# A change to a kernel

A Trainium2 kernel in Tile for eight cores. Each change is traced through the code before it is run; then its result is given, and at the end why.

## The inputs

From the reference program:

~~~python
D_MODEL = 2048
BATCH = 1
SEQ = 256
DEPTH = 2
MLA_HEADS = 8
MLA_Q_LORA = 512
MLA_KV_LORA = 512
MLA_NOPE = 128
MLA_ROPE = 64
MLA_V = 128
MLA_QK = MLA_NOPE + MLA_ROPE
MLSTM_HEADS = 4
MLSTM_DK = 128
MLSTM_DV = 256
MLSTM_CHUNK = 128
CONV_WIDTH = 4
FORGET_BIAS = 3.0
DIL_HEADS = 16
DIL_HEAD_DIM = 128
DIL_PATTERNS = ((128, 1), (512, 4), (2048, 16))
DIL_BLOCK = 128
Q_BLOCK = 128
D_FF = 4 * D_MODEL
ROPE_THETA = 10000.0
NORM_EPS = 1e-6
N_EVEN = (DEPTH + 1) // 2
N_ODD = DEPTH // 2
EVEN_SPLIT_SIZES = (MLA_Q_LORA, MLA_KV_LORA, MLA_ROPE, 2 * MLSTM_HEADS * MLSTM_DK,
                    MLSTM_HEADS * MLSTM_DV, MLSTM_HEADS, MLSTM_HEADS, MLSTM_HEADS * MLSTM_DV)
EVEN_IN = sum(EVEN_SPLIT_SIZES)
EVEN_MIX = MLA_HEADS * MLA_V + MLSTM_HEADS * MLSTM_DV
ODD_MIX = DIL_HEADS * DIL_HEAD_DIM
kernel_name = 'hybrid_mla_mlstm_dilated_trunk'
_drawn_inputs = setup_float32
def setup_float32(seed: int = 0) -> dict:
    key = jax.random.key(0)
    ks = jax.random.split(key, 18)
    f32 = jnp.float32
    res = (2 * DEPTH) ** -0.5
    def dense(k, shape, fan_in, gain=1.0):
        return jax.random.normal(k, shape, f32) * (gain * fan_in ** -0.5)
    def norm_gain(k, shape):
        return 1.0 + 0.05 * jax.random.normal(k, shape, f32)
    return {
        'x': jax.random.normal(ks[0], (BATCH, SEQ, D_MODEL), f32),
        'norm_mix': norm_gain(ks[1], (DEPTH, D_MODEL)),
        'norm_mlp': norm_gain(ks[2], (DEPTH, D_MODEL)),
        'ev_w_in': dense(ks[3], (N_EVEN, D_MODEL, EVEN_IN), D_MODEL),
        'mla_q_norm': norm_gain(ks[4], (N_EVEN, MLA_Q_LORA)),
        'mla_w_uq': dense(ks[5], (N_EVEN, MLA_Q_LORA, MLA_HEADS * MLA_QK), MLA_Q_LORA),
        'mla_kv_norm': norm_gain(ks[6], (N_EVEN, MLA_KV_LORA)),
        'mla_w_ukv': dense(ks[7], (N_EVEN, MLA_KV_LORA, MLA_HEADS * (MLA_NOPE + MLA_V)), MLA_KV_LORA),
        'mlstm_conv_w': dense(ks[8], (N_EVEN, CONV_WIDTH, 2 * MLSTM_HEADS * MLSTM_DK), CONV_WIDTH),
        'mlstm_conv_b': 0.01 * jax.random.normal(ks[9], (N_EVEN, 2 * MLSTM_HEADS * MLSTM_DK), f32),
        'mlstm_b_i': 0.1 * jax.random.normal(ks[10], (N_EVEN, MLSTM_HEADS), f32),
        'mlstm_b_f': FORGET_BIAS + 0.1 * jax.random.normal(ks[11], (N_EVEN, MLSTM_HEADS), f32),
        'ev_w_out': dense(ks[12], (N_EVEN, EVEN_MIX, D_MODEL), EVEN_MIX, res),
        'od_w_qkv': dense(ks[13], (N_ODD, D_MODEL, 3 * ODD_MIX), D_MODEL),
        'od_w_out': dense(ks[14], (N_ODD, ODD_MIX, D_MODEL), ODD_MIX, res),
        'mlp_w1': dense(ks[15], (DEPTH, D_MODEL, D_FF), D_MODEL),
        'mlp_w2': dense(ks[16], (DEPTH, D_FF, D_MODEL), D_FF, res),
        'norm_final': norm_gain(ks[17], (D_MODEL,)),
    }
def setup_float32(seed=0):
    import zlib
    import numpy as np
    out = dict(_drawn_inputs(seed))
    spreads = {}
    factors = {'norm_mix': 4.209,
     'mla_q_norm': 8.0,
     'mla_kv_norm': 8.0,
     'mlstm_conv_b': 200.0,
     'mlstm_b_i': 24.712,
     'mlstm_b_f': 64.0}
    for name, (base, spread) in spreads.items():
        noise = np.random.default_rng([zlib.crc32(name.encode()), seed]).standard_normal(out[name].shape)
        drawn = base * np.exp(spread * noise) if base else spread * noise
        out[name] = __import__('jax').numpy.asarray(drawn.astype(out[name].dtype))
    for name, factor in factors.items():
        out[name] = (out[name] * factor).astype(out[name].dtype)
    return out
def setup_inputs():
    return {k: jnp.asarray(v).astype(jnp.bfloat16) for k, v in setup_float32(0).items()}
~~~

## The kernel

This version passes the check below. Parts that the changes do not touch are left out, as marked.

~~~python
import numpy as np
import concourse.bass as bass
from concourse import mybir
BF = mybir.dt.bfloat16
F32 = mybir.dt.float32
F32R = mybir.dt.float32r
AF = mybir.ActivationFunctionType
OP = mybir.AluOpType
AX = mybir.AxisListType
GROUPS = [list(range(8))]
EPS = 1e-6
NEG = -1e30
def input_shard_spec():
    ax = ("core_a", "core_b", "hbm")
    return {
        "mla_w_uq": (None, None, ax),
        "mla_w_ukv": (None, None, ax),
        "ev_w_out": (None, None, ax),
        "od_w_out": (None, None, ax),
        "mlp_w1": (None, None, ax),
        "mlp_w2": (None, ax, None),
    }
def _tables():
    pos = np.arange(256, dtype=np.float32)
    def cs(d):
        half = d // 2
        inv = 10000.0 ** (-np.arange(half, dtype=np.float32) * 2.0 / d)
        ang = pos[:, None] * inv[None, :].astype(np.float32)
        return np.cos(ang), np.sin(ang)
# ... lines 30 to 43 left out
    def lg(c):
        return np.where(c > 0, np.log(np.maximum(c, 1e-9)) * sc, NEG)
# ... lines 46 to 48 left out
    def __init__(self, srcs):
        self.srcs, self.chunks, self.ids, self.arrival, self.uses = srcs, [], [], None, 2
    def tile(self, k, o, n=128):
        return self.chunks[k // 8][:, (k % 8) * 256 + o:(k % 8) * 256 + o + n]
class Plan:
    def __init__(self, slots):
        self.now, self.cost, self.dma = 11.0, 0.0, 10.0
        self.slots, self.count, self.free = slots, 0, set()
        self.procs, self.events, self.loads, self.emit_load = [], {}, [], None
    def spawn(self, gen, prio):
        self.procs.append([gen, self.now, prio, None])
    def fire(self, name):
        self.events[name] = self.now + self.cost
    def release(self, ids):
        self.free.update(ids)
    def used(self, w):
        w.uses -= 1
        if w.uses == 0:
            self.release(w.ids)
    def pump(self):
        while self.loads:
            w = self.loads[0]
            n = len(w.srcs)
            if any(i >= 0 and i not in self.free for i in range(self.count - self.slots, self.count - self.slots + n)):
                return
            w.ids = list(range(self.count, self.count + n))
            self.count += n
            self.emit_load(w)
            self.dma = max(self.dma, self.now) + 1.6 * n
            w.arrival = self.dma + 2.0
            self.loads.pop(0)
    def _ready(self, p):
        need = p[3]
        if need is None:
            return p[1]
        if isinstance(need, Weights):
            return None if need.arrival is None else max(p[1], need.arrival)
        if all(e in self.events for e in need):
            return max([p[1]] + [self.events[e] for e in need])
        return None
# ... lines 89 to 106 left out
def kernel(tc, ins, outs):
    nc = tc.nc
    SYNC = mybir.DependencyInfo(mybir.DependencyClass.Sync, mybir.DependencyReason.DATA)
# ... lines 110 to 114 left out
    with ExitStack() as es:
# ... lines 116 to 119 left out
        plan = Plan(24)
        recent = []
        def wdma(o, i, cost=1.5):
            ins_ = nc.sync.dma_start(out=o, in_=i)
            acc_ = 0.0
            for prev, c_ in reversed(recent):
                if acc_ >= 2.4:
                    tc.add_manual_dep(ins_.ins, prev.ins.name, SYNC, reason="pace weight loads")
                    break
                acc_ += c_
            recent.append((ins_, cost))
            return ins_
        def chunk():
            return wp.tile([128, 2048], BF, name="wch", tag="wch", bufs=plan.slots)
# ... lines 134 to 137 left out
        pv_ = nc.vector.partition_id()
# ... lines 139 to 141 left out
        def wcols(off, n):
            return win[:, bass.ds(off, n)].rearrange("(k p) n -> p k n", p=128)
        def k16(t):
            return t[:].rearrange("p (k n) -> p k n", k=16)
        def rows(ap):
            return ap.rearrange("o (k p) -> (o k) p", p=128)
        xn = [chunk() for h in range(2)]
        wA_ = [chunk() for _ in range(5)]
        wA = [k16(t) for t in wA_]
        G0 = cst.tile([24, 128], BF, name="G0")
        G = cst.tile([18, 128], BF, name="G")
        wkg = cst.tile([128, 16, 72], BF, name="wkg")
        T = cst.tile([128, 640], F32, name="T")
        wuq = cst.tile([128, 4, 192], BF, name="wuq")
        wukv = cst.tile([128, 4, 256], BF, name="wukv")
        xs = cst.tile([128, 2, 256], BF, name="xs")
        bif = cst.tile([128, 8], BF, name="bif")
# ... lines 159 to 162 left out
        wact = cst.tile([128, 1], F32, name="wact")
        wz = cst.tile([128, 512], BF, name="wz")
        nc.vector.memset(wz[:], 0.0)
        nc.scalar.activation(wact[:], wz[:, 0:1], AF.Exp)
        wdma(wA[0], wcols(pid * 128, 128), 2.9)
        wdma(xn[1][:], x[128:256, :])
        wdma(wkg[:, :, 0:64], win[:, 1024:1088].rearrange("(k p) n -> p k n", p=128), 1.4)
        wdma(wkg[:, :, 64:72], win[:, 3136:3144].rearrange("(k p) n -> p k n", p=128), 0.9)
        nc.scalar.dma_start(out=G[8:12, :], in_=ins["mlstm_conv_w"][0, :, bass.ds(pa_ // 2 * 128, 128)])
        nc.scalar.dma_start(out=G[12:16, :], in_=ins["mlstm_conv_w"][0, :, bass.ds(pa_ // 2 * 128 + 512, 128)])
        nc.scalar.dma_start(out=G[16:17, :], in_=ins["mlstm_conv_b"][0:1, bass.ds(pa_ // 2 * 128, 128)])
        nc.scalar.dma_start(out=G[17:18, :], in_=ins["mlstm_conv_b"][0:1, bass.ds(pa_ // 2 * 128 + 512, 128)])
        wdma(wuq[:], ins["mla_w_uq"][0].rearrange("(k p) n -> p k n", p=128), 1.1)
        wdma(wukv[:], ins["mla_w_ukv"][0].rearrange("(k p) n -> p k n", p=128), 0.8)
        wdma(T[:, 0:128], tab[:, 0:128], 0.2)
        wdma(wA[1], wcols(hd * 128 + 1088, 128), 2.9)
        wdma(wA[2], wcols(hd * 128 + 1600, 128), 2.9)
        wdma(wA[4], wcols(pid * 128 + 2112, 128), 2.9)
        wdma(wA[3], wcols(pid * 128 + 3144, 128), 2.9)
        wdma(xs[:], x[:, c256].rearrange("(h t) n -> t h n", t=128), 0.4)
        wdma(T[:, 128:640], tab[:, 128:640], 0.8)
        hT = [k16(chunk()) for h in range(2)]
        plan.count = 9
        plan.dma = 35.0
        def emit_load(w):
            for src in w.srcs:
                t = chunk()
                for j in range(2):
                    wdma(t[:, j * 1024:(j + 1) * 1024].rearrange("p (k n) -> p k n", k=4),
                         src[j * 512:(j + 1) * 512, :].rearrange("(k p) n -> p k n", p=128), 0.8)
                w.chunks.append(t)
        plan.emit_load = emit_load
        def load_cols(src):
            w = Weights([src[i * 1024:(i + 1) * 1024, :] for i in range(src.shape[0] // 1024)])
            plan.loads.append(w)
            return w
        wo0 = load_cols(ins["ev_w_out"][0])
        w1 = [load_cols(ins["mlp_w1"][0][:, j * 256:(j + 1) * 256]) for j in range(4)]
        w2 = [load_cols(ins["mlp_w2"][0][:, j * 256:(j + 1) * 256]) for j in range(8)]
        wq = [load_cols(ins["od_w_qkv"][0][:, bass.ds(pid * 256 + t * 2048, 256)]) for t in range(3)]
        wo1 = load_cols(ins["od_w_out"][0])
        w1b = [load_cols(ins["mlp_w1"][1][:, j * 256:(j + 1) * 256]) for j in range(4)]
        w2b = [load_cols(ins["mlp_w2"][1][:, j * 256:(j + 1) * 256]) for j in range(8)]
        idf = cst.tile([128, 128], F32, name="idf")
        nc.gpsimd.memset(idf[:], 0.0)
        nc.gpsimd.affine_select(out=idf[:], in_=idf[:], compare_op=OP.not_equal, fill=1.0, base=0,
                                pattern=[[-1, 128]], channel_multiplier=1)
        nc.gpsimd.dma_start(out=G[0:2, :], in_=rows(ins["norm_mlp"][0:1, c256g]))
        nc.gpsimd.dma_start(out=G[2:4, :], in_=rows(ins["norm_mix"][1:2, c256g]))
        nc.gpsimd.dma_start(out=G[4:6, :], in_=rows(ins["norm_mlp"][1:2, c256g]))
        nc.gpsimd.dma_start(out=G[6:8, :], in_=ins["norm_final"][c256g].rearrange("(k p) -> k p", p=128))
        nc.gpsimd.dma_start(out=bif[:, 0:4], in_=ins["mlstm_b_i"][0:1, :].to_broadcast([128, 4]))
        nc.gpsimd.dma_start(out=bif[:, 4:8], in_=ins["mlstm_b_f"][0:1, :].to_broadcast([128, 4]))
        idb = cst.tile([128, 128], BF, name="idb")
        nc.vector.tensor_copy(idb[:], idf[:])
        mhalf = cst.tile([128, 2], F32, name="mhalf")
        nc.vector.memset(mhalf[:], -0.5)
        onesf = cst.tile([128, 1], F32, name="onesf")
        nc.vector.memset(onesf[:], 1.0)
        onesb = cst.tile([128, 1], BF, name="onesb")
        nc.vector.memset(onesb[:], 1.0)
        nones = cst.tile([128, 128], F32, name="nones")
        nc.gpsimd.memset(nones[:], -1.0)
        ntriu = cst.tile([128, 128], F32, name="ntriu")
        nc.gpsimd.affine_select(out=ntriu[:], in_=nones[:], compare_op=OP.is_ge, fill=0.0, base=0,
                                pattern=[[1, 128]], channel_multiplier=-1)
        masks = cst.tile([128, 384], BF, name="masks")
        nc.gpsimd.memset(masks[:, 0:128], 0.0)
        nc.gpsimd.affine_select(out=masks[:, 0:128], in_=masks[:, 0:128], compare_op=OP.is_ge, fill=NEG, base=0,
                                pattern=[[-1, 128]], channel_multiplier=1)
        mcaus, moff, mdiag = masks[:, 0:128], masks[:, 128:256], masks[:, 256:384]
        def mla_tab(h):
            return T[:, h * 64:h * 64 + 32], T[:, h * 64 + 32:h * 64 + 64]
        def dil_tab(h):
            return T[:, 128 + h * 128:192 + h * 128], T[:, 192 + h * 128:256 + h * 128]
        def mm(o, lhsT, rhs, start, stop):
            plan.cost += rhs.shape[-1] * 0.52e-3 + {BF: 0.0, F32R: 0.06}.get(rhs.dtype, rhs.shape[-1] * 0.52e-3 + 0.1)
            return nc.tensor.matmul(o, lhsT=lhsT, rhs=rhs, start=start, stop=stop)
        def transpose(o, i, ident):
            plan.cost += i.shape[0] * 0.6e-3
            return nc.tensor.transpose(o, i, ident)
        def acc(name):
            return pp.tile([128, 512], F32, name=name, tag="acc")
        def tps(name):
            return pp.tile([128, 512], F32, name=name, tag="tps")
        def tpsb(name):
            return pp.tile([128, 1024], BF, name=name, tag="tps")
        def col(name, n=1, dt=F32, bufs=4):
            return act.tile([128, n], dt, name=name, tag=name, bufs=bufs)
        wps = tps("warm")
        for i in range(7):
            mm(wps[:], lhsT=wz[:, 0:128], rhs=wz[:], start=True, stop=True)
        g = cst.tile([128, 42], F32, name="g")
        gps = tpsb("gps")
        nc.tensor.transpose(gps[:, 0:24], G0[:], idb[0:24, 0:24])
        nc.vector.tensor_copy(g[:, 0:24], gps[:, 0:24])
        gq = cst.tile([128, 1], F32, name="gq")
        nc.vector.tensor_copy(gq[:], g[:, bass.ds(pv_ + 16, 1)])
        def late_gains():
            gps = tpsb("gps")
            nc.tensor.transpose(gps[:, 0:18], G[:], idb[0:18, 0:18])
            nc.vector.tensor_copy(g[:, 24:42], gps[:, 0:18])
        biff = cst.tile([128, 2], F32, name="biff")
        def late_bias():
            nc.vector.tensor_copy(biff[:], bif[:].rearrange("p (a h) -> p a h", a=2)[:, :, bass.ds(pv_ // 2, 1)].rearrange("p a o -> p (a o)"))
        def rsqrt_mean(dst, ssq, n):
            nc.vector.tensor_scalar(out=dst, in0=ssq, scalar1=1.0 / n, scalar2=EPS, op0=OP.mult, op1=OP.add)
            nc.gpsimd.tensor_tensor(out=dst, in0=dst, in1=mhalf[:, 0:dst.shape[1]], op=OP.pow)
        def bcast_row(c, name):
            ps = tps("bcps")
            mm(ps[:, 0:128], lhsT=c.to_broadcast([128, 128]), rhs=idf[:], start=True, stop=True)
            r = act.tile([128, 128], F32, name=name, tag=name)
            nc.scalar.copy(r[:], ps[:, 0:128])
            return r
        def bc(ap, shape):
            return ap.unsqueeze(1).to_broadcast(shape)
        def exchange(h, dst, src, gather=True):
            if dst.dtype == BF:
                dst, src = dst.bitcast(F32), src.bitcast(F32)
            with tc.collective(replica_groups=GROUPS, shared_outs=[dst], sems=1, stream=f"h{h}") as cc:
                (s,) = cc.sems
                if gather:
                    cc.remote_dma_broadcast_einops(dst, src, remote_sem=s, repeat="R p f -> S p R f")
                else:
                    cc.remote_dma_broadcast_einops(dst, src, remote_sem=s, rearrange="R p S f -> S p R f")
                cc.wait_inc(s, 16, acquire=[dst])
        def ev_tile(h, n):
            return act.tile([128, 8, n], BF, name=f"ev{h}", tag=f"ev{h}", bufs=2)
        def mine_tile(h, n):
            return act.tile([128, n], BF, name=f"mine{h}", tag=f"mine{h}", bufs=2)
        def stat_into(mine, n, sqs):
            ps = tps("stps")
            for i, sq in enumerate(sqs):
                mm(ps[:, 0:1], lhsT=sq, rhs=onesb[:], start=i == 0, stop=i == len(sqs) - 1)
            nc.vector.tensor_copy(mine[:, n:n + 2].bitcast(F32), ps[:, 0:1])
        def stats_of(ev, n):
            return ev[:, :, n:n + 2].bitcast(F32).rearrange("p r o -> p (r o)")
        r2_, krr, rs0, rsb0, evc, kr_nat, lo_ = {}, {}, {}, {}, {}, {}, {}
        qkraw = cst.tile([128, 2, 3 + 256], F32R, name="qkraw")
        nc.vector.memset(qkraw[:, :, 0:3].bitcast(F32), 0.0)
        dcw = cst.tile([128, 8, 128], F32R, name="dcw")
        wuqr = cst.tile([128, 4, 192], F32R, name="wuqr")
        wukvr = cst.tile([128, 4, 256], F32R, name="wukvr")
        lfs = cst.tile([128, 2], F32, name="lfs")
        lft = cst.tile([128, 2, 2], F32, name="lft")
        gts = cst.tile([128, 2, 2], F32, name="gts")
        kTm = cst.tile([128, 256], BF, name="kTm")
        vm = cst.tile([128, 2, 128], BF, name="vm")
        og, qTm, rhsA = {}, {}, {}
        qkT_, qkrT_ = {}, {}
        va = cst.tile([128, 2, 128], BF, name="va")
        kTd = cst.tile([128, 2, 256], BF, name="kTd")
        vd = cst.tile([128, 2, 256], BF, name="vd")
        minem, xres = {}, {}
        def do_in(h):
            lo = act.tile([128, 16, 128], BF, name="lo", tag=f"mp{h}", bufs=1)
            t = hT[h]
            lo_[h] = lo
            for i in range(2):
                ps = tpsb("xtp")
                for k in range(8):
                    transpose(ps[:, k * 128:(k + 1) * 128], xn[h][:, (8 * i + k) * 128:(8 * i + k + 1) * 128], idb[:])
                tr = act.tile([128, 8, 128], F32, name="tr", tag="tr")
                s_ = slice(8 * i, 8 * i + 8)
                nc.vector.tensor_tensor(out=tr[:], in0=ps[:].rearrange("p (k t) -> p k t", k=8),
                                        in1=g[:, s_].unsqueeze(2).to_broadcast([128, 8, 128]), op=OP.mult)
                nc.scalar.copy(t[:, s_, :], tr[:])
                (nc.gpsimd if i == 0 else nc.vector).tensor_tensor(out=lo[:, s_, :], in0=tr[:], in1=t[:, s_, :], op=OP.subtract)
        def do_c(h):
            ps1 = acc("ps1")
            for i, src in enumerate((hT[h], lo_[h])):
                for k in range(16):
                    mm(ps1[:, 0:128], lhsT=wA[0][:, k], rhs=src[:, k], start=i == 0 and k == 0, stop=i == 1 and k == 15)
            mine = act.tile([128, 130], F32R, name=f"minec{h}", tag=f"minec{h}", bufs=1)
            sq = act.tile([128, 128], F32, name="sqc", tag="dg")
            nc.scalar.activation(sq[:], ps1[:, 0:128], AF.Square)
            nc.vector.tensor_scalar(out=mine[:, 0:128], in0=ps1[:, 0:128], scalar1=gq[:], scalar2=None, op0=OP.mult)
            sps = tps("stps")
            mm(sps[:, 0:1], lhsT=sq[:], rhs=onesf[:], start=True, stop=True)
            nc.vector.tensor_copy(mine[:, 128:130], sps[:, 0:1].to_broadcast([128, 2]))
            ev = act.tile([128, 8, 130], F32R, name=f"evc{h}", tag=f"ev{h}", bufs=2)
            exchange(h, ev[:], mine[:])
            evc[h] = ev
            plan.fire(f"c{h}")
        def do_stat(h):
            ssq = col("ssq")
            sqx = act.tile([128, 2048], BF, name="sqj", tag="tr")
            nc.scalar.activation(sqx[:], xn[h][:], AF.Square, accum_out=ssq[:])
            rs = col("rs0")
            rsqrt_mean(rs[:], ssq[:], 2048.0)
            rs0[h] = rs
            r2 = col("r2")
            nc.vector.tensor_scalar(out=r2[:], in0=rs[:], scalar1=rs[:], scalar2=1.0 / 512.0, op0=OP.mult, op1=OP.mult)
            r2_[h] = r2
        def do_kg(h):
            ps2 = tps("gkr")
            for i, src in enumerate((hT[h], lo_[h])):
                for k in range(16):
                    mm(ps2[:, 0:72], lhsT=src[:, k], rhs=wkg[:, k], start=i == 0 and k == 0, stop=i == 1 and k == 15)
            nc.vector.scalar_tensor_tensor(
                out=gts[:, :, h:h + 1],
                in0=ps2[:, 64:72].rearrange("p (a n) -> p a n", a=2)[:, :, bass.ds(pv_ // 2, 1)],
                scalar=rs0[h][:], in1=biff[:].unsqueeze(2), op0=OP.mult, op1=OP.add)
            kr = act.tile([128, 64], F32, name="kr", tag="kr")
            nc.vector.tensor_scalar(out=kr[:], in0=ps2[:, 0:64], scalar1=rs0[h][:], scalar2=None, op0=OP.mult)
            kr2 = kr[:].rearrange("p (a n) -> p a n", a=2)
            cos, sin = mla_tab(h)
            ka = act.tile([128, 2, 32], F32, name="ka", tag="ra")
            kb = act.tile([128, 2, 32], F32, name="kb", tag="rb")
            ko = act.tile([128, 64], F32, name="ko", tag="ko")
            nc.vector.tensor_tensor(out=ka[:], in0=kr2, in1=bc(cos, [128, 2, 32]), op=OP.mult)
            nc.vector.tensor_tensor(out=kb[:], in0=kr2, in1=bc(sin, [128, 2, 32]), op=OP.mult)
            nc.vector.tensor_tensor(out=ko[:, 0:32], in0=ka[:, 0], in1=kb[:, 1], op=OP.subtract)
            nc.vector.tensor_tensor(out=ko[:, 32:64], in0=ka[:, 1], in1=kb[:, 0], op=OP.add)
            krr[h] = ko
            plan.fire(f"kr{h}")
        def do_gates():
            f = gts[:, 1, :]
            nc.vector.scalar_tensor_tensor(out=lft[:, 0], in0=f, scalar=-1.0, in1=f, op0=OP.mult, op1=OP.min)
            nc.scalar.activation(lft[:, 0], lft[:, 0], AF.Exp)
            nc.scalar.activation(lft[:, 1], lft[:, 0], AF.Ln, bias=1.0)
            nc.scalar.activation(wact[:], wz[:, 0:1], AF.Exp)
            nc.vector.scalar_tensor_tensor(out=lfs[:], in0=f, scalar=0.0, in1=lft[:, 1], op0=OP.min, op1=OP.subtract)
        def do_conv(h, psqk):
            rsb = rsb0[h]
            c0 = 3 + h * 128
            nc.vector.tensor_tensor(out=qkraw[:, :, c0:c0 + 128], in0=psqk[:, 0:256].rearrange("p (a t) -> p a t", a=2),
                                    in1=bc(rsb[:], [128, 2, 128]), op=OP.mult)
            return c0
        def do_conv2(h, c0):
            psc = tps("conv")
            for a in range(2):
                for j in range(4):
                    mm(psc[:, a * 128:(a + 1) * 128], lhsT=dcw[:, 4 * a + j], rhs=qkraw[:, a, c0 - 3 + j:c0 - 3 + j + 128],
                       start=j == 0, stop=j == 3)
            cv = act.tile([128, 2, 128], F32, name="cv", tag="cv")
            for a in range(2):
                nc.vector.tensor_scalar(out=cv[:, a], in0=psc[:, a * 128:(a + 1) * 128], scalar1=g[:, 40 + a:41 + a], scalar2=None, op0=OP.add)
            tq = act.tile([128, 2, 128], F32, name="tq", tag="tq")
            nc.scalar.activation(tq[:], cv[:], AF.Tanh, scale=0.5)
            q_ = act.tile([128, 128], BF, name="qTm", tag="qTm")
            nc.vector.scalar_tensor_tensor(out=q_[:], in0=tq[:, 0], scalar=1.0, in1=cv[:, 0], op0=OP.add, op1=OP.mult)
            nc.vector.scalar_tensor_tensor(out=kTm[:, h * 128:(h + 1) * 128], in0=tq[:, 1], scalar=1.0, in1=cv[:, 1], op0=OP.add, op1=OP.mult)
            qTm[h] = q_
        def do_v(h):
            ps = tps("psv")
            for k in range(16):
                mm(ps[:, 0:128], lhsT=hT[h][:, k], rhs=wA[4][:, k], start=k == 0, stop=k == 15)
            nc.scalar.mul(vm[:, h], ps[:, 0:128], rs0[h][:])
        def do_o(h):
            ps = tps("pso")
            for k in range(16):
                mm(ps[:, 0:128], lhsT=wA[3][:, k], rhs=hT[h][:, k], start=k == 0, stop=k == 15)
            o_ = act.tile([128, 128], F32, name="og", tag="og", bufs=1)
            nc.vector.tensor_tensor(out=o_[:], in0=ps[:, 0:128], in1=rsb0[h][:], op=OP.mult)
            th = act.tile([128, 128], F32, name="oth", tag="oth")
            nc.scalar.activation(th[:], o_[:], AF.Tanh, scale=0.5)
            og[h] = th
        def until(t):
            return max(0.0, t - plan.now - plan.cost), None, None
        def g_start():
            do_in(0)
            yield until(16.0)
            do_c(0)
            do_in(1)
            late_gains()
            late_bias()
            yield until(20.0)
            do_c(1)
            do_stat(0)
            do_stat(1)
            plan.release([0, 1, 2])
            yield until(24.0)
            for h in range(2):
                do_kg(h)
                rsb0[h] = bcast_row(rs0[h][:], "rsb0")
            for j in range(8):
                nc.vector.tensor_scalar(out=dcw[:, j], in0=idf[:], scalar1=g[:, 32 + j:33 + j], scalar2=None, op0=OP.mult)
            nc.scalar.copy(wuqr[:], wuq[:])
            nc.vector.tensor_copy(wukvr[:], wukv[:])
            do_gates()
            plan.fire("gates")
            c0s = []
            psqk = [acc("psqk") for h in range(2)]
            for j, t in ((0, 27.0), (1, 30.0)):
                for h in range(2):
                    yield until(t)
                    for k in range(16):
                        mm(psqk[h][:, j * 128:(j + 1) * 128], lhsT=wA[1 + j][:, k], rhs=hT[h][:, k], start=k == 0, stop=k == 15)
                    if j == 1:
                        c0s.append(do_conv(h, psqk[h]))
            for h in range(2):
                yield until(33.0)
                do_conv2(h, c0s[h])
                plan.fire(f"qk{h}")
                do_v(h)
                plan.fire(f"v{h}")
            for h in range(2):
                yield until(36.0)
                do_o(h)
                plan.fire(f"o{h}")
            plan.release(range(3, 9))
            yield until(38.0)
            for h in range(2):
                ps = tpsb("xrt")
                for j in range(2):
                    transpose(ps[:, j * 128:(j + 1) * 128], xs[:, h, j * 128:(j + 1) * 128], idb[:])
                xt = act.tile([128, 2, 128], F32, name=f"xres{h}", tag=f"xres{h}", bufs=2)
                nc.scalar.copy(xt[:], ps[:, 0:256].rearrange("p (a t) -> p a t", a=2))
                xres[h] = xt
            nc.vector.tensor_copy(masks[:, 128:384], T[:, 384:640])
        def pv_transposes(P, h):
            pt = tpsb("ptps")
            for b in range(h + 1):
                transpose(pt[:, b * 128:(b + 1) * 128], P[:, b * 128:(b + 1) * 128], idb[:])
            PT = act.tile([128, 2, 128], BF, name="PT", tag="PT", bufs=6)
            nc.vector.tensor_copy(PT[:, 0:h + 1], pt[:, 0:128 * (h + 1)].rearrange("p (b t) -> p b t", b=h + 1))
            return PT
        def g_mlstm(h):
            yield 0.5, None, ("gates",)
            lf = lfs[:, h:h + 1]
            yield 3.5, None, None
            nk = 128 * (h + 1)
            ps = tps("aps")
            def rowmat(b):
                o = ps[:, b * 128:(b + 1) * 128]
                mm(o, lhsT=gts[:, 0, b:b + 1].to_broadcast([128, 128]), rhs=idf[:], start=True, stop=False)
                mm(o, lhsT=lfs[:, b:b + 1].to_broadcast([128, 128]), rhs=ntriu[:], start=False, stop=b != h)
                if b == 1:
                    mm(o, lhsT=lfs[:, 0:1].to_broadcast([128, 128]), rhs=nones[:], start=False, stop=False)
                if b == h:
                    mm(o, lhsT=idb[:], rhs=mcaus, start=False, stop=True)
            for b in range(h + 1):
                rowmat(b)
            psb = tps("bps")
            mm(psb[:, 0:1], lhsT=ntriu[:], rhs=lf, start=True, stop=h == 0)
            if h == 1:
                mm(psb[:, 0:1], lhsT=nones[:], rhs=lfs[:, 0:1], start=False, stop=True)
            mx = col("mx")
            nc.vector.tensor_reduce(out=mx[:], in_=ps[:, 0:nk], axis=AX.X, op=OP.max)
            nmx = col("nmx")
            nc.vector.tensor_scalar(out=nmx[:], in0=mx[:], scalar1=0.0, scalar2=-1.0, op0=OP.max, op1=OP.mult)
            p = act.tile([128, 256], F32, name="pm", tag="pm")
            nc.scalar.activation(p[:, 0:nk], ps[:, 0:nk], AF.Exp, bias=nmx[:])
            fl = col("fl")
            nc.vector.tensor_scalar(out=fl[:], in0=psb[:, 0:1], scalar1=nmx[:], scalar2=85.0, op0=OP.add, op1=OP.min)
            nc.scalar.activation(fl[:], fl[:], AF.Exp)
            yield 3.0, None, (f"qk{h}",)
            yield 3.2, None, None
            pss = tps("sps")
            mm(pss[:, 0:nk], lhsT=qTm[h][:], rhs=kTm[:, 0:nk], start=True, stop=True)
            W = act.tile([128, 256], F32, name="Wm", tag="Wm")
            den = col("den")
            nc.vector.scalar_tensor_tensor(out=W[:, 0:nk], in0=pss[:, 0:nk], scalar=0.25 * 128.0 ** -0.5, in1=p[:, 0:nk],
                                           op0=OP.mult, op1=OP.mult, accum_out=den[:])
            nc.vector.scalar_tensor_tensor(out=den[:], in0=den[:], scalar=-1.0, in1=den[:], op0=OP.mult, op1=OP.max)
            nc.vector.tensor_tensor(out=den[:], in0=den[:], in1=fl[:], op=OP.max)
            nc.vector.reciprocal(den[:], den[:])
            Wb = act.tile([128, 256], BF, name="Wb", tag="Wb")
            nc.vector.tensor_scalar(out=Wb[:, 0:nk], in0=W[:, 0:nk], scalar1=den[:], scalar2=0.5, op0=OP.mult, op1=OP.mult)
            yield 1.8, None, (f"v{h}",)
            WT = pv_transposes(Wb, h)
# ... lines 525 to 527 left out
            for b in range(h + 1):
                mm(pso[:, 0:128], lhsT=vm[:, b], rhs=WT[:, b], start=b == 0, stop=b == h)
            nc.vector.scalar_tensor_tensor(out=minem[h][:, 128:256], in0=og[h][:], scalar=1.0, in1=pso[:, 0:128], op0=OP.add, op1=OP.mult)
            plan.fire(f"mlstm{h}")
        def softmax(psS, nk, scale):
            mx = col("smx")
            nc.vector.tensor_reduce(out=mx[:], in_=psS[:, 0:nk], axis=AX.X, op=OP.max)
            nc.vector.tensor_scalar(out=mx[:], in0=mx[:], scalar1=-scale, scalar2=None, op0=OP.mult)
            p = act.tile([128, 256], BF, name="pa", tag="pa", bufs=4)
            den = col("sden")
            nc.scalar.activation(p[:, 0:nk], psS[:, 0:nk], AF.Exp, bias=mx[:], scale=scale, accum_out=den[:])
            nc.vector.reciprocal(den[:], den[:])
            nc.vector.tensor_scalar(out=p[:, 0:nk], in0=p[:, 0:nk], scalar1=den[:], scalar2=None, op0=OP.mult)
            return p
        def g_mla(h):
            yield 0.0, None, (f"c{h}", f"kr{h}")
            yield max(6.0, 29.0 - plan.now), None, None
            ev = evc[h]
            ssq = col("ssqc", 2)
            nc.vector.tensor_reduce(out=ssq[:], in_=ev[:, :, 128:129].bitcast(F32).rearrange("p (a r) o -> p a (r o)", a=2), axis=AX.X, op=OP.add)
            rs = rs0[h]
            rr = col("rr", 2)
            nc.vector.tensor_scalar(out=rr[:], in0=ssq[:], scalar1=r2_[h][:], scalar2=EPS, op0=OP.mult, op1=OP.add)
            nc.gpsimd.tensor_tensor(out=rr[:], in0=rr[:], in1=mhalf[:, 0:2], op=OP.pow)
            nc.vector.tensor_scalar(out=rr[:], in0=rr[:], scalar1=rs[:], scalar2=None, op0=OP.mult)
            ps = acc("psq")
            for k in range(4):
                mm(ps[:, 0:192], lhsT=ev[:, k, 0:128], rhs=wuqr[:, k], start=k == 0, stop=k == 3)
            for k in range(4):
                mm(ps[:, 192:448], lhsT=ev[:, 4 + k, 0:128], rhs=wukvr[:, k], start=k == 0, stop=k == 3)
            qk = act.tile([128, 2, 128], F32, name="qkn", tag="qkn")
            qr = ps[:, 128:192].rearrange("p (a n) -> p a n", a=2)
            cos, sin = mla_tab(h)
            ra = act.tile([128, 2, 32], F32, name="ra", tag="ra")
            rb = act.tile([128, 2, 32], F32, name="rb", tag="rb")
            ro = act.tile([128, 64], F32, name="ro", tag="ro")
            nc.scalar.mul(qk[:, 0], ps[:, 0:128], rr[:, 0:1])
            nc.vector.scalar_tensor_tensor(out=ra[:], in0=qr, scalar=rr[:, 0:1], in1=bc(cos, [128, 2, 32]), op0=OP.mult, op1=OP.mult)
            nc.vector.scalar_tensor_tensor(out=rb[:], in0=qr, scalar=rr[:, 0:1], in1=bc(sin, [128, 2, 32]), op0=OP.mult, op1=OP.mult)
            nc.scalar.mul(qk[:, 1], ps[:, 192:320], rr[:, 1:2])
            nc.vector.tensor_tensor(out=ro[:, 0:32], in0=ra[:, 0], in1=rb[:, 1], op=OP.subtract)
            nc.vector.tensor_tensor(out=ro[:, 32:64], in0=ra[:, 1], in1=rb[:, 0], op=OP.add)
            nc.scalar.mul(va[:, h], ps[:, 320:448], rr[:, 1:2])
            yield 1.5, None, None
            tp = tps("mtp")
            transpose(tp[:, 0:128], qk[:, 0], idf[:])
            transpose(tp[:, 128:256], qk[:, 1], idf[:])
            transpose(tp[0:64, 256:384], krr[h][:], idf[:])
            transpose(tp[0:64, 384:512], ro[:], idf[:])
            qkT = cst.tile([128, 2, 128], F32R, name=f"qkT{h}")
            qkrT = cst.tile([64, 2, 128], F32R, name=f"qkrT{h}")
            nc.scalar.copy(qkT[:], tp[:, 0:256].rearrange("p (a t) -> p a t", a=2))
            nc.vector.tensor_copy(qkrT[:], tp[0:64, 256:512].rearrange("p (a t) -> p a t", a=2))
            qkT_[h], qkrT_[h] = qkT, qkrT
            yield 0.9, None, (() if h == 0 else ("kTa",))
            nk = 128 * (h + 1)
            S = tps("Sa")
            for b in range(h + 1):
                o = S[:, b * 128:(b + 1) * 128]
                mm(o, lhsT=qkT[:, 0], rhs=qkT_[b][:, 1], start=True, stop=False)
                mm(o, lhsT=qkrT[:, 1], rhs=qkrT_[b][:, 0], start=False, stop=b != h)
                if b == h:
                    mm(o, lhsT=idb[:], rhs=mcaus, start=False, stop=True)
            if h == 0:
                plan.fire("kTa")
            p = softmax(S, nk, 192.0 ** -0.5)
            yield 2.0, None, None
            PT = pv_transposes(p, h)
            yield 0.6, None, None
            pso = tps("oa")
            for b in range(h + 1):
                mm(pso[:, 0:128], lhsT=va[:, b], rhs=PT[:, b], start=b == 0, stop=b == h)
            nc.scalar.copy(minem[h][:, 0:128], pso[:, 0:128])
            plan.fire(f"mla{h}")
        EX = 4.2
        def send_x(h, xt, gi):
            mine = mine_tile(h, 258)
            for j in range(2):
                nc.vector.tensor_scalar(out=mine[:, j * 128:(j + 1) * 128], in0=xt[:, j], scalar1=g[:, gi + j:gi + j + 1],
                                        scalar2=None, op0=OP.mult)
            sq = act.tile([128, 2, 128], BF, name="sqx", tag="sqx")
            nc.scalar.activation(sq[:], xt[:], AF.Square)
            return mine, sq
        def send_x2(h, mine, sq):
            stat_into(mine, 256, [sq[:, 0], sq[:, 1]])
            ev = ev_tile(h, 258)
            exchange(h, ev[:], mine[:])
            plan.dma = max(plan.dma, plan.now) + 1.5
            return ev
        def g_out(h, ev, ws, kmap, gi):
            yield EX, h, ws
            ps = acc("pso")
            for m in range(2):
                for i in range(16):
                    k, src = kmap(i, ev)
                    mm(ps[:, m * 128:(m + 1) * 128], lhsT=ws.tile(k, m * 128), rhs=src, start=i == 0, stop=i == 15)
            plan.used(ws)
            xt = act.tile([128, 2, 128], F32, name=f"xres{h}", tag=f"xres{h}", bufs=2)
            nc.vector.tensor_tensor(out=xt[:], in0=ps[:, 0:256].rearrange("p (a t) -> p a t", a=2), in1=xres[h][:], op=OP.add)
            xres[h] = xt
            mine, sq = send_x(h, xt, gi)
            yield 1.0, None, None
            return send_x2(h, mine, sq)
        def g_mlp(h, ev, wa, wb):
            yield EX, 10 + h, wa[0]
            ssq = col("ssqx")
            nc.vector.tensor_reduce(out=ssq[:], in_=stats_of(ev, 256), axis=AX.X, op=OP.add)
            rs = col("rs2")
            nc.vector.tensor_scalar(out=rs[:], in0=ssq[:], scalar1=1.0 / 2048.0, scalar2=EPS, op0=OP.mult, op1=OP.add)
            nc.vector.reciprocal(rs[:], rs[:])
            ht = act.tile([128, 8, 128], BF, name=f"hid{h}", tag=f"hid{h}", bufs=1)
            for b in range(2):
                ps = acc("hps")
                for m in range(4):
                    mc = b * 4 + m
                    yield 0.0, None, wa[mc // 2]
                    for k in range(16):
                        mm(ps[:, m * 128:(m + 1) * 128], lhsT=wa[mc // 2].tile(k, mc % 2 * 128),
# ... lines 646 to 648 left out
                r = act.tile([128, 512], F32, name="relu", tag="relu", bufs=3)
# ... lines 650 to 654 left out
            mp = act.tile([128, 8, 256], BF, name=f"mp{h}", tag=f"mp{h}", bufs=1)
            for b in range(4):
                ps = acc("pps")
                for m in range(4):
# ... lines 659 to 661 left out
                    for k in range(8):
                        mm(ps[:, m * 128:(m + 1) * 128], lhsT=wb[mc // 2].tile(k, mc % 2 * 128), rhs=ht[:, k], start=k == 0, stop=k == 7)
# ... lines 664 to 677 left out
            xt = act.tile([128, 2, 128], F32, name=f"xres{h}", tag=f"xres{h}", bufs=2)
# ... lines 679 to 683 left out
        def g_dil(h, ev):
# ... lines 685 to 691 left out
            for j, dst in enumerate((ps[:, 0:256], ps[:, 256:512], psv[:, 0:256])):
                if j:
                    yield 0.0, None, wq[j]
                for k in range(16):
                    mm(dst, lhsT=ev[:, k // 2, (k % 2) * 128:(k % 2) * 128 + 128], rhs=wq[j].tile(k, 0, 256), start=k == 0, stop=k == 15)
                plan.used(wq[j])
                if j == 1:
                    cos, sin = dil_tab(h)
                    da = act.tile([128, 4, 2, 64], F32, name="da", tag="relu", bufs=3)
                    db = act.tile([128, 4, 2, 64], F32, name="db", tag="relu", bufs=3)
                    qkr = act.tile([128, 4, 128], BF, name="qkr", tag="qkn")
# ... lines 703 to 714 left out
            qT = act.tile([128, 2, 128], BF, name="qTd", tag="qTa")
# ... lines 716 to 720 left out
            P = []
            for a in range(2):
                S = tps("Sd")
# ... lines 724 to 728 left out
            PT = []
# ... lines 730 to 742 left out
        def g_final(h, xt):
            xg = act.tile([128, 2, 128], BF, name="xg", tag="qTa")
            for j in range(2):
                nc.vector.tensor_scalar(out=xg[:, j], in0=xt[:, j], scalar1=g[:, 30 + j:31 + j], scalar2=None, op0=OP.mult)
            sq = act.tile([128, 2, 128], BF, name="sqx", tag="sqx")
# ... lines 748 to 760 left out
            o = act.tile([128, 8, 256], BF, name="o", tag=f"mp{h}", bufs=1)
            nc.vector.tensor_scalar(out=o[:], in0=ev[:, :, 0:256], scalar1=rs[:], scalar2=None, op0=OP.mult)
            nc.sync.dma_start(out=out[0, h * 128:(h + 1) * 128, :], in_=o[:].rearrange("p r n -> p (r n)"))
        def kmap0(i, ev):
            return (i, ev[:, i, 0:128]) if i < 8 else (i, ev[:, i - 8, 128:256])
        def kmap1(i, ev):
            return i, ev[:, i // 2, (i % 2) * 128:(i % 2) * 128 + 128]
# ... lines 768 to 791 left out
~~~

## The check

Each version is built for the chip and then run in the instruction-level simulator with its race detector on. The run must end, and the outputs must be finite and agree with the reference within bounds. A version can fail by a data race, a semaphore race, a deadlock, NaN or inf, wrong values, a read of memory that it has not written, or a refusal by the build. The simulator fills memory that was never written with NaN and refuses most reads of bytes that still belong to an earlier tile. Tile gives a tile its slot at its first write; tiles of one tag take their slots in the order in which the code first writes them, while other ready work may be reordered; a deadlock over slots is found when the kernel is built. The race detector takes semaphore waits and drains, with what follows from them, as order. Queue order serves between TensorE's matmuls and transposes, except in the row-tile case below; on another engine it does not order a compute instruction's write after an earlier compute instruction's read, whatever the distance. It also counts as data races, when nothing orders them, two engines on one PSUM bank and 32-partition quadrant, reads included; two matmuls from different row tiles of one tiling mode into one bank and quadrant; and two Pool instructions in which different Q7 cores both read or both write the same 16 partitions, the cores being counted from each operand's start partition. A wait on an engine's compute instruction covers its earlier compute instructions. Most reads of SBUF or PSUM bytes last written under another tensor's name are refused, padding included.

## Change 1, to the kernel above

~~~diff
--- before.py
+++ after.py
@@ -257,7 +257,6 @@
         nc.tensor.transpose(gps[:, 0:24], G0[:], idb[0:24, 0:24])
         nc.vector.tensor_copy(g[:, 0:24], gps[:, 0:24])
         gq = cst.tile([128, 1], F32, name="gq")
-        nc.vector.tensor_copy(gq[:], g[:, bass.ds(pv_ + 16, 1)])
         def late_gains():
             gps = tpsb("gps")
             nc.tensor.transpose(gps[:, 0:18], G[:], idb[0:18, 0:18])
@@ -314,25 +313,36 @@
         kTd = cst.tile([128, 2, 256], BF, name="kTd")
         vd = cst.tile([128, 2, 256], BF, name="vd")
         minem, xres = {}, {}
-        def do_in(h):
-            lo = act.tile([128, 16, 128], BF, name="lo", tag=f"mp{h}", bufs=1)
-            t = hT[h]
-            lo_[h] = lo
-            for i in range(2):
-                ps = tpsb("xtp")
-                for k in range(8):
-                    transpose(ps[:, k * 128:(k + 1) * 128], xn[h][:, (8 * i + k) * 128:(8 * i + k + 1) * 128], idb[:])
-                tr = act.tile([128, 8, 128], F32, name="tr", tag="tr")
-                s_ = slice(8 * i, 8 * i + 8)
-                nc.vector.tensor_tensor(out=tr[:], in0=ps[:].rearrange("p (k t) -> p k t", k=8),
-                                        in1=g[:, s_].unsqueeze(2).to_broadcast([128, 8, 128]), op=OP.mult)
-                nc.scalar.copy(t[:, s_, :], tr[:])
-                (nc.gpsimd if i == 0 else nc.vector).tensor_tensor(out=lo[:, s_, :], in0=tr[:], in1=t[:, s_, :], op=OP.subtract)
-        def do_c(h):
-            ps1 = acc("ps1")
-            for i, src in enumerate((hT[h], lo_[h])):
-                for k in range(16):
-                    mm(ps1[:, 0:128], lhsT=wA[0][:, k], rhs=src[:, k], start=i == 0 and k == 0, stop=i == 1 and k == 15)
+        xps, trs = {}, {}
+        def idle_pe(n):
+            for i in range(n):
+                mm(wps[:], lhsT=wz[:, 0:128], rhs=wz[:], start=True, stop=True)
+        def do_tr(h, i):
+            ps = tpsb("xtp")
+            for k in range(8):
+                transpose(ps[:, k * 128:(k + 1) * 128], xn[h][:, (8 * i + k) * 128:(8 * i + k + 1) * 128], idb[:])
+            xps[h, i] = ps
+        def do_hi(h, i):
+            tr = act.tile([128, 8, 128], F32, name="tr", tag="tr")
+            s_ = slice(8 * i, 8 * i + 8)
+            nc.vector.tensor_tensor(out=tr[:], in0=xps[h, i][:].rearrange("p (k t) -> p k t", k=8),
+                                    in1=g[:, s_].unsqueeze(2).to_broadcast([128, 8, 128]), op=OP.mult)
+            nc.scalar.copy(hT[h][:, s_, :], tr[:])
+            trs[h, i] = tr
+        def do_lo(h, i, eng):
+            if i == 0:
+                lo_[h] = act.tile([128, 16, 128], BF, name="lo", tag=f"mp{h}", bufs=1)
+            s_ = slice(8 * i, 8 * i + 8)
+            eng.tensor_tensor(out=lo_[h][:, s_, :], in0=trs[h, i][:], in1=hT[h][:, s_, :], op=OP.subtract)
+        cps = {}
+        def do_c(h, i):
+            if i == 0:
+                cps[h] = acc("ps1")
+            src = (hT[h], lo_[h])[i]
+            for k in range(16):
+                mm(cps[h][:, 0:128], lhsT=wA[0][:, k], rhs=src[:, k], start=i == 0 and k == 0, stop=i == 1 and k == 15)
+        def do_cpost(h):
+            ps1 = cps[h]
             mine = act.tile([128, 130], F32R, name=f"minec{h}", tag=f"minec{h}", bufs=1)
             sq = act.tile([128, 128], F32, name="sqc", tag="dg")
             nc.scalar.activation(sq[:], ps1[:, 0:128], AF.Square)
@@ -344,12 +354,14 @@
             exchange(h, ev[:], mine[:])
             evc[h] = ev
             plan.fire(f"c{h}")
-        def do_stat(h):
-            ssq = col("ssq")
-            sqx = act.tile([128, 2048], BF, name="sqj", tag="tr")
-            nc.scalar.activation(sqx[:], xn[h][:], AF.Square, accum_out=ssq[:])
+        xssq = {}
+        def do_sq(h):
+            xssq[h] = col("ssq")
+            sqx = act.tile([128, 2048], BF, name="sqj", tag=f"ev{h}", bufs=2)
+            nc.scalar.activation(sqx[:], xn[h][:], AF.Square, accum_out=xssq[h][:])
+        def do_rs(h):
             rs = col("rs0")
-            rsqrt_mean(rs[:], ssq[:], 2048.0)
+            rsqrt_mean(rs[:], xssq[h][:], 2048.0)
             rs0[h] = rs
             r2 = col("r2")
             nc.vector.tensor_scalar(out=r2[:], in0=rs[:], scalar1=rs[:], scalar2=1.0 / 512.0, op0=OP.mult, op1=OP.mult)
@@ -370,10 +382,10 @@
             ka = act.tile([128, 2, 32], F32, name="ka", tag="ra")
             kb = act.tile([128, 2, 32], F32, name="kb", tag="rb")
             ko = act.tile([128, 64], F32, name="ko", tag="ko")
-            nc.vector.tensor_tensor(out=ka[:], in0=kr2, in1=bc(cos, [128, 2, 32]), op=OP.mult)
-            nc.vector.tensor_tensor(out=kb[:], in0=kr2, in1=bc(sin, [128, 2, 32]), op=OP.mult)
-            nc.vector.tensor_tensor(out=ko[:, 0:32], in0=ka[:, 0], in1=kb[:, 1], op=OP.subtract)
-            nc.vector.tensor_tensor(out=ko[:, 32:64], in0=ka[:, 1], in1=kb[:, 0], op=OP.add)
+            nc.gpsimd.tensor_tensor(out=ka[:], in0=kr2, in1=bc(cos, [128, 2, 32]), op=OP.mult)
+            nc.gpsimd.tensor_tensor(out=kb[:], in0=kr2, in1=bc(sin, [128, 2, 32]), op=OP.mult)
+            nc.gpsimd.tensor_tensor(out=ko[:, 0:32], in0=ka[:, 0], in1=kb[:, 1], op=OP.subtract)
+            nc.gpsimd.tensor_tensor(out=ko[:, 32:64], in0=ka[:, 1], in1=kb[:, 0], op=OP.add)
             krr[h] = ko
             plan.fire(f"kr{h}")
         def do_gates():
@@ -421,30 +433,49 @@
         def until(t):
             return max(0.0, t - plan.now - plan.cost), None, None
         def g_start():
-            do_in(0)
-            yield until(16.0)
-            do_c(0)
-            do_in(1)
+            do_tr(0, 0)
+            do_tr(0, 1)
+            idle_pe(4)
+            do_hi(0, 0)
+            do_hi(0, 1)
+            do_lo(0, 0, nc.gpsimd)
+            do_lo(0, 1, nc.vector)
+            do_sq(0)
+            do_c(0, 0)
+            idle_pe(1)
+            do_tr(1, 0)
+            do_tr(1, 1)
+            do_c(0, 1)
+            nc.vector.tensor_copy(gq[:], g[:, bass.ds(pv_ + 16, 1)])
+            do_hi(1, 0)
+            do_cpost(0)
+            do_lo(1, 0, nc.gpsimd)
+            do_hi(1, 1)
+            do_sq(1)
+            do_rs(0)
+            do_kg(0)
+            do_lo(1, 1, nc.vector)
             late_gains()
             late_bias()
-            yield until(20.0)
-            do_c(1)
-            do_stat(0)
-            do_stat(1)
+            rsb0[0] = bcast_row(rs0[0][:], "rsb0")
+            idle_pe(4)
+            do_c(1, 0)
+            do_c(1, 1)
+            do_cpost(1)
+            tc.keep_in_program_order(nc.gpsimd.tensor_copy(wuqr[:], wuq[:]))
+            tc.keep_in_program_order(nc.gpsimd.tensor_copy(wukvr[:], wukv[:]))
+            do_rs(1)
+            do_kg(1)
+            rsb0[1] = bcast_row(rs0[1][:], "rsb0")
+            do_gates()
+            plan.now = 26.0
+            plan.fire("gates")
+            for j in range(8):
+                tc.keep_in_program_order(nc.gpsimd.tensor_scalar(out=dcw[:, j], in0=idf[:], scalar1=g[:, 32 + j:33 + j], scalar2=None, op0=OP.mult))
             plan.release([0, 1, 2])
-            yield until(24.0)
-            for h in range(2):
-                do_kg(h)
-                rsb0[h] = bcast_row(rs0[h][:], "rsb0")
-            for j in range(8):
-                nc.vector.tensor_scalar(out=dcw[:, j], in0=idf[:], scalar1=g[:, 32 + j:33 + j], scalar2=None, op0=OP.mult)
-            nc.scalar.copy(wuqr[:], wuq[:])
-            nc.vector.tensor_copy(wukvr[:], wukv[:])
-            do_gates()
-            plan.fire("gates")
+            psqk = [acc("psqk") for h in range(2)]
             c0s = []
-            psqk = [acc("psqk") for h in range(2)]
-            for j, t in ((0, 27.0), (1, 30.0)):
+            for j, t in ((0, 26.0), (1, 30.5)):
                 for h in range(2):
                     yield until(t)
                     for k in range(16):
@@ -452,13 +483,15 @@
                     if j == 1:
                         c0s.append(do_conv(h, psqk[h]))
             for h in range(2):
-                yield until(33.0)
+                yield until(32.8)
                 do_conv2(h, c0s[h])
                 plan.fire(f"qk{h}")
+            for h in range(2):
+                yield until(33.5)
                 do_v(h)
                 plan.fire(f"v{h}")
             for h in range(2):
-                yield until(36.0)
+                yield until(36.5)
                 do_o(h)
                 plan.fire(f"o{h}")
             plan.release(range(3, 9))
@@ -541,7 +574,7 @@
             return p
         def g_mla(h):
             yield 0.0, None, (f"c{h}", f"kr{h}")
-            yield max(6.0, 29.0 - plan.now), None, None
+            yield (24.5 if h == 0 else 30.0) - plan.now, None, None
             ev = evc[h]
             ssq = col("ssqc", 2)
             nc.vector.tensor_reduce(out=ssq[:], in_=ev[:, :, 128:129].bitcast(F32).rearrange("p (a r) o -> p a (r o)", a=2), axis=AX.X, op=OP.add)
~~~

### Trace

1. The diff, hunk by hunk.
 - The `gq` copy leaves its place after `gq = cst.tile(...)`.
 - `do_in` splits into `do_tr` (PSUM tag `tps`), `do_hi` (tag `tr`, `hT`) and `do_lo` (tag `mp{h}`). `idle_pe` writes `wps` again.
 - `do_c` splits into `do_c(h, i)` (PSUM tag `acc`, dict `cps`) and `do_cpost`.
 - `do_stat` splits into `do_sq` (junk tile moved from tag `tr` to `ev{h}`) and `do_rs`.
 - The four rope operations in `do_kg` move from Vector to Pool.
 - `g_start` is reordered. `dcw`, `wuqr` and `wukvr` are now made on Pool. `plan.now` is set to 26.0, yield times change, and the `do_conv2` and `do_v` loops separate.
 - `g_mla` changes its second yield.

2. `gq`. Its new write is `nc.vector.tensor_copy(gq[:], g[:, bass.ds(pv_ + 16, 1)])`, placed after `do_c(0, 1)`. Is there a reader before it? The only printed reader is `scalar1=gq[:]` in `do_cpost`, first called two lines later. Columns 16 to 23 of `g` come from `g[:, 0:24]`, written during setup. The new place still precedes the reader.

3. `do_tr`, `do_hi`, `do_lo`. The first trip is h=0, i=0: `xps[0,0]` is filled by eight transposes of 128 columns, 1024 bf16, which is 2048 bytes or one bank. `do_hi(0,0)` reads it times `g[:, 0:8]` into `tr` and copies to `hT[0][:, 0:8]`. `do_lo(0,0)` creates `lo_[0]` and subtracts on Pool, with SBUF operands only.
 A middle trip is (1,0): its transposes follow `do_c(0,0)`, `do_hi(1,0)` follows, and `do_lo(1,0)` makes `lo_[1]`. The last is (1,1): `do_hi(1,1)`, then `do_lo(1,1, nc.vector)`.
 Is any half of `lo` consumed before it is made? `do_c(0,1)` and `do_kg(0)` read `lo_[0]` after both halves. `do_c(1,1)` and `do_kg(1)` come after `do_lo(1,1)`. For tag `tr`, at most two tiles are live at once, since `do_lo(0,0)` and `do_lo(0,1)` precede `do_hi(1,0)`. The order of producers here is sound.

4. `wps` reuse. `idle_pe(4)` after the first transposes, `idle_pe(1)` and the later `idle_pe(4)` all write `wps`, so one `tps` bank stays held until the last of these. Does that block slots? Between them the tag takes `gps`, four `xtp`, one `stps`, one `gkr`, a second `gps` and one `bcps`. Each is evacuated by an operation printed ahead of the last idle matmuls, so the others can turn over while one bank stays held. The `bufs` of `pp` and the exact choice of slots are in left-out lines, so this cannot be counted to the end. The data itself is harmless: nobody reads `wps`, and its writers are all full-row matmuls on TensorE, whose matmuls complete in program order by the Trainium skill's TensorE page.

5. `do_c` and `do_cpost`. For h=0 the group opens at `i == 0 and k == 0` and closes at `i == 1 and k == 15`, 32 matmuls into `cps[0][:, 0:128]`. Between the halves, `idle_pe(1)` and eight-block transposes intervene. Could their start flag clear the open group? The zero region is one 2 KiB bank by the Trainium skill's PSUM page. `wps` and `xtp` are separate live tiles of another tag, hence other banks. The group is undisturbed.

6. `do_sq` in tag `ev{h}`. Sizes: 2048 bf16 is 4096 bytes; `evc` is 8*130*4 = 4160; `ev_tile(h, 258)` is 8*258*2 = 4128. The slot is already 4160, so no space grows. First writes for `ev0`: `sqj` takes one slot, then `evc0` the other. Could a peer's broadcast land on `sqj`? `evc0` takes the second buffer, and the later `ev_tile` waits for the release of `sqj`, with the exchange declared through `shared_outs`. `sqj` is never read, only its `accum_out`. `xssq[h]` is written before `do_rs(h)` reads it. No failure follows from the printed lines.

7. Pool operations. `ka`, `kb`, `ko`, `kr`, `T`, `idf`, `g`, `wuq` and `wukv` are SBUF tiles, so the rule that Pool cannot touch PSUM is kept; the PSUM read of `ps2` stays on Vector. Do different Q7 cores meet on the same partitions? Every operand starts at partition 0 and covers 128 rows, so each core keeps its own 16. `dcw` reads `g[:, 32:40]`, written by `late_gains`, which runs earlier in the new order.

8. `do_kg` and its inputs, in the new `g_start`. The sequence is `do_rs(0)`, `do_kg(0)`, `do_lo(1, 1, nc.vector)`, `late_gains()`, `late_bias()`. The inputs of `do_kg(0)` are:
 - `rs0[0]`, written by `do_rs(0)` just before;
 - `hT[0]` and `lo_[0]`, complete by step 3;
 - `wkg` and `T`, loaded by DMA during setup;
 - `in1=biff[:].unsqueeze(2)` in the `scalar_tensor_tensor` that makes `gts[:, :, 0:1]`.
 Who writes `biff` before that? The tile is declared as `biff = cst.tile([128, 2], F32, name="biff")`, and its writer is the single copy inside `def late_bias()`. That function is only defined at that point; its body runs when called. The call now stands two calls after `do_kg(0)`. Before the change, `late_bias()` stood before `yield until(20.0)`, ahead of both trips.
 The setup DMA fills `bif`, a different tile. No other printed line writes `biff`, and the left-out lines before its declaration cannot name it.

9. Can scheduling rescue that read? Dependencies follow traced order: the read at `do_kg(0)` comes first and the copy becomes a later write that must wait for the earlier reader. The copy therefore cannot move ahead of it. On trip h=0 the operand has no producer, while trip h=1 comes after `late_bias()` and is fine. If the bytes were simply read, they would be the simulator's NaN fill, or bytes without this tile's name. With op1 as add, column 0 of `gts` for both gates would carry NaN into `do_gates` and `g_mlstm(0)`. The first event is the unwritten read itself.

10. Remaining places. `plan.release([0, 1, 2])` now follows `do_sq(1)` and both halves of `do_c(1)`, so the last uses of `xn` and `wA[0]` are past. `do_kg(1)` reads `rs0[1]` after `do_rs(1)`. `bcast_row` for each h follows its `rs0`. The `dcw` matmuls come after the Pool writes in traced order. In `g_mla`, the delay `(24.5 if h == 0 else 30.0) - plan.now` may be negative, and how `run` treats it is left out.

11. Weighing. The held `wps` bank and the negative delay rest on unseen lines, and neither shows a failure. The read of `biff` in `do_kg(0)` before `late_bias()` is certain on every schedule and precedes any output. The forecast is a read of memory never written; NaN spreading or a refusal at build time would be other faces of the same fault.

Verdict before the run: it reads memory that it has not written, or goes out of bounds (chance of passing: 4 in 100).

### Result

The version read memory that it had not written, or went out of bounds.

~~~text
concourse.bass_interp.WorkerFailure: Worker process crashed during simulation: 2 (exit code 1), 3 (exit code 1)
Worker 2 raised RuntimeError: Attempt to read data for sbuf tensor biff_198 (id: 35) accessed memory that's uninitialized
(The other workers' errors are in this exception's `raised`, and on stderr.)
~~~

## Trying a fix

Step 8 found this fault: the `biff_198` that worker 2 names as uninitialized is the `in1=biff[:]` operand of `do_kg(0)`. The repair must put `late_bias()` before that call; it needs only `bif`, so moving this one call suffices.

~~~diff
--- before.py
+++ after.py
@@ -454,8 +454,8 @@
             do_sq(1)
             do_rs(0)
+            late_bias()
             do_kg(0)
             do_lo(1, 1, nc.vector)
             late_gains()
-            late_bias()
             rsb0[0] = bcast_row(rs0[0][:], "rsb0")
             idle_pe(4)
~~~

The Vector copy now writes both columns of `biff` before either `do_kg` reads them, and its source `bif` is filled by two setup DMAs. No tile, slot or byte is added. `late_gains()` still precedes `dcw`, the first printed reader of columns 24 to 41 of `g`. A second fault hidden by the first, in the held `wps` bank, in `sqj` under `ev{h}` or in the Pool work, remains possible, but none follows from the printed lines. Chance of passing: 86 in 100.

The patched version passed the check.

The run confirms that moving `late_bias()` ahead of `do_kg(0)` cures the fault: `biff` has its producer. It was not run on a chip. The added line and the removed line are one move and were tested together. The rest of the change stays; the patch gives up only that `do_kg(0)`, `do_lo(1, 1, nc.vector)` and `late_gains()` are traced ahead of the copy. The call could also stand anywhere earlier in `g_start`.

## Why change 1 failed

The check's text gives the rule: memory never written may as a rule not be read. A copy traced after a read cannot supply it, because Tile makes the later write wait for the earlier reader. Before the change, `late_bias()` stood ahead of both `do_kg` calls.

On a chip the fault would most likely do harm too (inferred, not run): the instruction would read whatever bytes lay in the tile's place, and they would be added into column 0 of both gates.

The trace in hindsight. The forecast of the trace was right, and by the real cause; steps 8 and 9 decide it.

Two steps miscount. Step 4 says that "between them the tag takes" `gps`, "four `xtp`", one `stps`, one `gkr`, a second `gps` and one `bcps`. From the first `idle_pe(4)` to the last, only two `xtp` tiles are taken, those of `do_tr(1, 0)` and `do_tr(1, 1)`, and only one `gps`, that of `late_gains()`. The list is right only when counted from the first write of `wps` in the setup. Step 8 says that `late_bias()` stands two calls after `do_kg(0)`; it is the third call after it, with `do_lo(1, 1, nc.vector)` and `late_gains()` between. Neither miscount touches the cause.

The held `wps` bank, whose slot count rested on left-out lines, and the possibly negative delay in `g_mla` are both in the patched version, which passed, so neither fails this check.

To carry over. When calls inside a generator are reordered, list for each moved call every tile it reads and see that the call that writes it still comes first, including writers hidden in small helper functions that run only when called. For a moved writer, look for its readers in the same way.
